# A change to a kernel

A Trainium2 kernel in raw Bass. Each change is traced through the code before it is run; then its result is given, and at the end why.

## The inputs

From the reference program:

~~~python
D_MODEL = 2048
BATCH = 1
SEQ = 256
DEPTH = 1
GRID_W = 64
N_META = 16
EPS = 1e-6
NEG_INF = -1e30
NA_HEADS = 8
NA_HEAD_DIM = 128
NA_WIN_ROWS = 8
NA_WIN_COLS = 16
NA_COL_BLOCK = 16
NA_KEY_COLS = NA_COL_BLOCK + NA_WIN_COLS
MLA_HEADS = 8
MLA_Q_RANK = 512
MLA_KV_RANK = 256
MLA_NOPE_DIM = 128
MLA_ROPE_DIM = 64
MLA_V_DIM = 128
MLA_QK_DIM = MLA_NOPE_DIM + MLA_ROPE_DIM
ROPE_THETA = 10000.0
Q_BLOCK = 128
D_FF = 5632
CONV_W = 3
NA_WIDTH = NA_HEADS * NA_HEAD_DIM
MLA_WIDTH = MLA_HEADS * MLA_V_DIM
D_MIX = NA_WIDTH + MLA_WIDTH
IN_COLS = 3 * NA_WIDTH + MLA_Q_RANK + MLA_KV_RANK + MLA_ROPE_DIM
IN_SPLITS = [NA_WIDTH, 2 * NA_WIDTH, 3 * NA_WIDTH, 3 * NA_WIDTH + MLA_Q_RANK, 3 * NA_WIDTH + MLA_Q_RANK + MLA_KV_RANK]
CONV_WIDTH = 3
CONV_GROUPS = 8
D_CONV = D_MODEL // 2
HGRN_HEADS = 8
HGRN_DK = 128
HGRN_DV = (D_MODEL // 2) // HGRN_HEADS
D_HGRN_K = HGRN_HEADS * HGRN_DK
D_HGRN_V = HGRN_HEADS * HGRN_DV
CHUNK = 64
N_MOD = 6
D_IN = sum(SPLITS)
def setup_inputs(seed=0):
    out = dict(first_inputs(seed))
    for name, value in second_inputs(seed + 1).items():
        if name != "x":
            out[name + "_2"] = value
    return out
def setup_inputs(seed=0):
    import zlib
    import numpy as np
    out = dict(_drawn_inputs(seed))
    spreads = {}
    factors = {'conv_b': 8.0,
     'b_ada_2': 3.462,
     'norm_mix_g_2': 8.0,
     'lb_param_2': 39.951,
     'gnorm_g_2': 200.0,
     'norm_ffn_g_2': 64.0,
     'norm_final_g_2': 21.337}
    for name, (base, spread) in spreads.items():
        noise = np.random.default_rng([zlib.crc32(name.encode()), seed]).standard_normal(out[name].shape)
        drawn = base * np.exp(spread * noise) if base else spread * noise
        out[name] = __import__('jax').numpy.asarray(drawn.astype(out[name].dtype))
    for name, factor in factors.items():
        out[name] = (out[name] * factor).astype(out[name].dtype)
    return out
~~~

## The kernel

This version passes the check below. Parts that the changes do not touch are left out, as marked.

~~~python
from contextlib import ExitStack
import numpy as np
import concourse.bass as bass
from concourse import mybir
F32 = mybir.dt.float32
F32R = mybir.dt.float32r
ALU = mybir.AluOpType
ACT = mybir.ActivationFunctionType
AX = mybir.AxisListType
P = 128
D = 2048
KD = D // P
# ... lines 13 to 53 left out
        rot[i, 32 + i] = 1.0
    put("rot", rot)
    inv = np.float32(10000.0) ** (-np.arange(0, 64, 2, dtype=np.float32) / np.float32(64))
    ang = np.arange(T, dtype=np.float32)[None, :] * inv[:, None]
    put("cos", np.concatenate([np.cos(ang), np.cos(ang)], 0).astype(np.float32))
    put("sin", np.concatenate([np.sin(ang), np.sin(ang)], 0).astype(np.float32))
    qc = np.arange(P) % GRID
    start = np.clip(qc - WIN // 2, 0, GRID - WIN)
    kc = np.arange(SEQ) % GRID
    ok = (kc[None, :] >= start[:, None]) & (kc[None, :] < start[:, None] + WIN)
    put("namask", np.where(ok, 0.0, NEG).astype(np.float32))
    put("eps", np.full((P, 1), EPS, np.float32))
    return out
def level_masks():
    s = np.arange(P)[:, None]
    t = np.arange(P)[None, :]
    masks = [(s == t)]
    for m in LEVELS:
        masks.append((s // (2 * m) == t // (2 * m)) & ((s // m) % 2 == 0) & ((t // m) % 2 == 1))
# ... lines 73 to 78 stand in the diff
NGC = 3
X0, XQ, XKV, XB, XHID, XOC, XOH = "x", "q", "kv", "b", "hid", "oc", "oh"
PAIR = [(0, 128), (128, 128)]
Q0 = META - 2
QT = [(META, P), (META + P, P), (Q0, META - Q0)]
KT = [(META, P), (META + P, P), (0, META)]
class Gemm:
    def __init__(self, operand, t0, t1, tiles, banks):
        self.operand, self.t0, self.t1, self.tiles, self.banks = operand, t0, t1, tiles, banks
        self.slabs, self.use, self.done = [], [], 0
def make_plan():
    slabs, gemms, order = [], {}, []
    uses = [0] * 4
    parity = [0]
    def add(key, w, k0, nk, c0, ncols, operand, t0, t1, tiles=PAIR, banks=None):
        if banks is None:
            banks = ([0, 1], [2, 3])[parity[0]]
            parity[0] ^= 1
        banks = banks[:len(tiles)]
# ... lines 98 to 109 left out
    for g in range(2):
        add(("cq", g), "w_in", 0, 16, 3072 + 256 * g, 256, X0, Q0, T)
    add(("ckv", 0), "w_in", 0, 16, 3584, 256, X0, 0, T)
    add(("kpe", 0), "w_in", 0, 16, 3840, 64, X0, 0, T, [(0, 64)])
# ... lines 114 to 156 left out
    def start(self, name, gen, slow=False, front=False):
        self.named[name] = gen
        self.pumps[gen] = 0
        queue = self.slow if slow else self.quick
        queue.insert(0 if front else len(queue), gen)
# ... lines 162 to 191 left out
def pause(n):
    for _ in range(n):
        yield
# ... lines 195 to 210 left out
N_IN, N_CQ, N_CKV, N_B, N_A, N_FFN1, N_MIX2, N_FFN2 = range(8)
PAIR_BASE = {N_IN: 0, N_CQ: 8, N_CKV: 10}
# ... lines 213 to 220 left out
def build(nc, A, out):
    ctx = ExitStack()
    with ctx:
# ... lines 224 to 263 left out
        kpe = sb("kpe", [64, T])
        kpe2 = sb("kpe2", [64, T])
        shared = cursor[0]
        cq = sb("cq", [P, 4, T])
        ckv = sb("ckv", [P, 2, T])
# ... lines 269 to 333 left out
        def norm_src(n, i):
            if n == N_CQ:
                return cq[:, i, Q0:T]
            if n == N_CKV:
                return ckv[:, i, :]
# ... lines 339 to 361 left out
        def last_use(key, j):
            g = GEMMS[key]
            return s_bank[g.banks[j]], g.use[j]
# ... lines 365 to 452 left out
        def tensor_program(pe):
            lanes = Lanes()
            ada_done = [0]
            def gemm(key, ready=None, hold=False):
                g = GEMMS[key]
                x = OPERAND[g.operand]
                n = g.t1 - g.t0
                for j, b in enumerate(g.banks):
                    if g.use[j] > 1:
                        pe.wait_ge(s_bank[b], g.use[j] - 1)
                for i in g.slabs:
                    _, _, k0, nk, _, ncols = SLABS[i]
                    last = i == g.slabs[-1]
                    h = wh[i % NS][:, 0:nk * ncols].rearrange("p (c n) -> p c n", c=nk)
                    l = wl[i % NS][:, 0:nk * ncols].rearrange("p (c n) -> p c n", c=nk)
                    for c in range(nk):
                        k = k0 + c
                        if c == 0:
                            pe.wait_ge(s_lo, 2 * i + 1)
                        if c == nk // 2:
                            pe.wait_ge(s_lo, 2 * i + 2)
                        if ready is not None:
                            ready(k)
                        end = last and c == nk - 1
                        for j, (o, w) in enumerate(g.tiles):
                            dst = ps[g.banks[j]][0:w, 0:n]
                            pe.matmul(dst, h[:, c, o:o + w], x[:, 0, k, g.t0:g.t1], start=(k == 0), stop=False)
                            pe.matmul(dst, h[:, c, o:o + w], x[:, 1, k, g.t0:g.t1], start=False, stop=False)
                            m = pe.matmul(dst, l[:, c, o:o + w], x[:, 0, k, g.t0:g.t1], start=False, stop=end)
                            if c == nk - 1 and j == len(g.tiles) - 1:
                                m.then_inc(s_slab, 1)
                        if c in ticks(nk) and not (hold and last):
                            lanes.pump(c == nk - 1 or c == nk // 2 - 1)
# ... lines 486 to 520 left out
                pairs = NORM_CHUNKS[n] // 2
                bufs = pair_bufs(n)
                m = T - NORM_T0[n]
                if n:
                    pe.wait_ge(s_rs, n)
                for i in range(pairs):
                    pe.wait_ge(s_pd, PAIR_BASE[n] + i + 1)
                    pe.matmul(PX[2][:, 0:m], ones, bufs[i % len(bufs)][0][:, 0:m], start=(i == 0), stop=(i == pairs - 1)).then_inc(s_pp, 1)
            def square_sums(n):
                m = T - (NORM_T0[n] if n < 8 else 16)
                who = "b" if n == N_B else "a"
                count, bufs, bank = SQ_COUNT[n], sq_bufs(n), PX[2]
                pe.wait_ge(s_rs, n)
                if n == N_B:
                    pe.wait_ge(s_sq[who], SQ_ACT[n] + count - 1)
                pe.wait_ge(s_sp[who], SQ_POOL[n] + count - 3)
                pe.matmul(bank[:, 0:m], ones, sq_acc(n)[:, 0:m], start=True, stop=False)
                pe.wait_ge(s_sq[who], SQ_ACT[n] + count - 1)
                pe.matmul(bank[:, 0:m], ones, bufs[(count - 3) % len(bufs)][:, 0:m], start=False, stop=False)
# ... lines 540 to 549 stand in the diff
                yield from pause(2)
                pe.wait_ge(s_kr, 1)
                pe.matmul(PX[1][0:64, 0:T], C("rot", 64, 64), kpe[:, :], start=True, stop=True).then_inc(s_krp, 1)
            def finish(n, *after):
                while lanes.running(*after):
                    yield
                yield from pause(2)
                square_sums(n)
                yield
# ... lines 559 to 565 stand in the diff
                    if k == 15:
                        pe.wait_ge(s_acc, i + 1)
                        if g:
                            pe.wait_ge(s_mod, g)
                        for j in range(4):
                            m = pe.transpose(PX[3][:, 128 * j:128 * j + 128], ada_acc[:, 128 * j:128 * j + 128], ident)
                        m.then_inc(s_apm, 1)
                        yield
                        ada_done[0] = g + 1
            def mod_until(g):
                while ada_done[0] < g:
                    lanes.pump()
            def rstds(lane):
                bank, k2, q2 = PX[lane], lane_r[lane], lane_p[lane]
                pe.matmul(bank[:, 0:T], ones, k2[:, :], start=True, stop=True)
                for j, (t, _) in enumerate(QT):
                    m = pe.matmul(bank[:, 400 + j:401 + j], q2[:, t:t + P], ones[:, 0:1], start=True, stop=True)
                m.then_inc(s_lpe[lane], 1)
            def attend(lane, ACT_EV, DVE_EV, n, v, qk, keys_of):
# ... lines 585 to 637 left out
                yield from attend(lane, MLA_ACT, MLA_DVE, n, v, [(q, k), (qr, kr)], lambda j: T)
            def na(j, p):
                lane, n = j, p
                q, k, v = sets_of(2 * p + j, j)
                yield from pause(PAUSES[4])
                if n == 0:
                    pe.wait_ge(s_kr, 4)
                pe.wait_ge(s_lact[lane], event(NA_ACT, "a3", n))
                rstds(lane)
                yield MORE
                yield MORE
                yield MORE
                yield from pause(PAUSES[5])
                pe.wait_ge(s_lact[lane], event(NA_ACT, "sq", n))
                yield from attend(lane, NA_ACT, NA_DVE, n, v, [(q, k)], keys_na)
            pe.wait_ge(s_cst, 16)
            pair_sums(N_IN)
            x_in = normed(N_IN)
# ... lines 656 to 663 stand in the diff
                if o[0] == "m":
                    lanes.drain("latent", "key_rope")
                    gemm_by_head(("qup", p), normed(N_CQ) if p == 0 else None)
                    lanes.reach(LAST_SCORES, "mla0", "mla1")
                    gemm_by_head(("kvup", p), normed(N_CKV) if p == 0 else None)
                    lanes.drain("mla0", "mla1")
                    lanes.start("mla1", mla(1, p), front=True)
                    lanes.start("mla0", mla(0, p), front=True)
                    if p == 3:
                        lanes.start("fin_b", finish(N_B, "mla0", "mla1"))
                    continue
                n = "qkv".index(o[0])
                gemm(("na", p, n))
                if o[0] == "v":
                    lanes.drain("na0", "na1")
                    lanes.start("na1", na(1, p), front=True)
                    lanes.start("na0", na(0, p), front=True)
            lanes.start("fin_a", finish(N_A, "na0", "na1"))
# ... lines 682 to 702 left out
            def hgrn(p):
# ... lines 704 to 707 left out
                for j in range(2):
                    pe.wait_ge(*last_use(("i", p), j))
# ... lines 710 to 718 left out
                for lv in range(8):
                    bank = (bA, bB)[lv % 2]
                    q, k = (hq, hk) if lv == 0 else (hQs[lv % 2], hKs[lv % 2])
                    if lv == 0:
                        for j in range(2):
                            pe.wait_ge(*last_use(("q", p), j))
# ... lines 725 to 792 left out
        def gpsimd_program(pool):
            lanes = Lanes()
            ada_done = [0]
            def gemm(key, hold=False):
                for i in GEMMS[key].slabs:
                    nk = SLABS[i][3]
                    last = i == GEMMS[key].slabs[-1]
                    for c in sorted(ticks(nk)):
                        if not (hold and last):
                            lanes.pump(c == nk - 1 or c == nk // 2 - 1)
            def norm_lows(n):
                t0 = NORM_T0[n]
                m = T - t0
                bufs = nx_bufs(n)
                for i in range(1, NORM_CHUNKS[n], 2):
                    if NORM_SHIFT[n]:
                        pool.wait_ge(s_ny, NORM_Y[n] + i // 2 + 1)
                    else:
                        pool.wait_ge(s_nh, NORM_X[n] + i + 1)
                    pool.tensor_tensor(NORM_DST[n][:, 1, i, t0:T], bufs[i % len(bufs)][:, 0:m],
                                       NORM_DST[n][:, 0, i, t0:T].bitcast(F32), ALU.subtract).then_inc(s_nlp, 1)
                    if i % 4 == 3:
                        yield
            def squares(n, i):
                who = "b" if n == N_B else "a"
                count, bufs = SQ_COUNT[n], sq_bufs(n)
                m = T - (NORM_T0[n] if n < 8 else 16)
                if 1 <= i < count - 2:
                    pool.wait_ge(s_sq[who], SQ_ACT[n] + i + 1)
                    if i > 1:
                        pool.wait_ge(s_sp[who], SQ_POOL[n] + i - 1)
# ... lines 824 to 833 stand in the diff
                    yield
                yield from pause(2)
                yield
                yield from norm_lows(n)
            def attend():
                yield MORE
                yield from pause(PAUSES[0])
                for j in range(3):
                    for _ in range(5):
                        yield MORE
                    yield from pause(PAUSES[1] if j < 2 else PAUSES[2])
                    yield MORE
                    yield from pause(PAUSES[3])
                    yield MORE
                    yield MORE
            def mla(j, p):
                lane, n = 2 + j, p
                q2, k2 = lane_p[lane][0:64, Q0:T], lane_r[lane][0:64, :]
                pool.wait_ge(s_lact[lane], event(MLA_ACT, "a2", n))
# ... lines 853 to 862 left out
            def na(j, p):
                pool.wait_ge(s_bias[j], 96 * (p + 1))
                pool.tensor_tensor(na_bias[j][:, :, META:T], na_bias[j][:, :, META:T],
                                   C("namask", 256).unsqueeze(1).to_broadcast([P, 2, 256]), ALU.add).then_inc(s_nab[j], 1)
                yield from pause(PAUSES[4])
                for _ in range(3):
                    yield MORE
                yield from pause(PAUSES[5])
                yield from attend()
                squares(N_A, 2 * p + j)
            def ada():
                w = A["w_ada_2"].rearrange("(c p) n -> p c n", p=P)
                def fetch(i):
                    g, k = divmod(i, 16)
                    if i >= NADA:
                        pool.wait_ge(s_acc, i - NADA + 1)
                    pool.dma_start(ada_raw[i % NADA][:, :], w[:, k, 512 * g:512 * g + 512]).then_inc(s_ada[i % NADA], 16)
                for lane in range(4):
# ... lines 881 to 887 stand in the diff
                        fetch(i + AHEAD)
                    yield
                    if k == 15:
                        yield
                        ada_done[0] = g + 1
            def mod_until(g):
                while ada_done[0] < g:
                    lanes.pump()
            pool.memset(small[:, 251:252], 1.0).then_inc(s_one, 1)
            for h in range(HEADS):
# ... lines 898 to 906 stand in the diff
                if o[0] == "m":
                    lanes.drain("latent")
                    gemm(("qup", p))
                    lanes.reach(LAST_SCORES, "mla0", "mla1")
                    gemm(("kvup", p))
                    lanes.drain("mla0", "mla1")
                    lanes.start("mla1", mla(1, p), front=True)
                    lanes.start("mla0", mla(0, p), front=True)
                    if p == 3:
                        lanes.start("fin_b", finish(N_B, "mla0", "mla1"))
                    continue
                gemm(("na", p, "qkv".index(o[0])))
                if o[0] == "v":
                    lanes.drain("na0", "na1")
                    lanes.start("na1", na(1, p), front=True)
                    lanes.start("na0", na(0, p), front=True)
            lanes.start("fin_a", finish(N_A, "na0", "na1"))
            lanes.drain("fin_b")
# ... lines 925 to 984 left out
            for q in range(4):
                x = H[:, 4 * q + 1, 16:T]
                pool.wait_ge(s_rr, 9)
                pool.wait_ge(*last_use((2, "down", 1, 2 * q), 1))
                pool.tensor_tensor(x, x, rstd[:, 0:SEQ], ALU.mult).then_inc(s_fp, 1)
        def scalar_program(act):
# ... lines 991 to 1003 left out
            def gemm(key, hold=False):
                for i in GEMMS[key].slabs:
                    nk = SLABS[i][3]
                    held = hold and i == GEMMS[key].slabs[-1]
                    split(2 * (i + 1) if held else 2 * (i + 2) + 1)
                    for c in range(nk):
                        if held:
                            continue
                        if c in ticks(nk):
                            lanes.pump(c == nk - 1 or c == nk // 2 - 1)
                        if c == nk // 2 - 1:
                            split(2 * (i + 3))
# ... lines 1016 to 1022 left out
                    evicted = 1
                for c in range(nk):
                    if c == nk - 1:
                        if not lanes.reached(LAST_SCORES, *held):
                            lanes.pump()
                            lanes.reach(LAST_SCORES, *held)
                            c = nk
                        for head in range(evicted, 2):
                            evict(head)
                    if c < nk and c in ticks(nk):
                        lanes.pump(c == nk - 1 or c == nk // 2 - 1)
                    if c == nk // 2 - 1:
                        split(2 * (i + 3))
                lanes.reach(LAST_SCORES, *held)
            def ready_sqrt():
                act.activation(small[:, 250:251], small[:, 251:252], ACT.Sqrt)
            def pair_squares(n):
                bufs = pair_bufs(n)
                m = T - NORM_T0[n]
# ... lines 1042 to 1047 stand in the diff
            def root(n):
                m = T - (NORM_T0[n] if n < 8 else 16)
                if n in PAIR_BASE:
                    act.wait_ge(s_pp, PAIR_BASE[n] + NORM_CHUNKS[n] // 2)
                else:
                    act.wait_ge(s_ss, SQ_ORDER.index(n) + 1)
                if n:
                    act.wait_ge(s_nx, NORM_X[n])
                act.activation(rstd[:, 0:m], PX[2][:, 0:m], ACT.Sqrt, bias=eps, scale=1.0 / (NORM_D[n] if n < 8 else D)).then_inc(s_rs, 1)
            def norm_his(n, slab_done):
                t0 = NORM_T0[n]
                m = T - t0
                count = NORM_CHUNKS[n]
                if slab_done:
                    act.wait_ge(s_slab, slab_done)
                def shifted(i):
                    if NORM_SHIFT[n] and i % 2:
                        x = nx_bufs(n)[i % len(nx_bufs(n))][:, 0:m]
                        act.activation(x, x, ACT.Identity, bias=norm_shift(n, i)).then_inc(s_ny, 1)
# ... lines 1067 to 1076 left out
                    else:
                        act.activation(h, x, ACT.Copy).then_inc(s_nh, 1)
                    if i >= 2:
                        shifted(i - 2)
                    if i == 11 and n > N_A:
                        split(halves[0] + 2)
                    if i % 4 == 3:
                        yield
                shifted(count - 2)
                shifted(count - 1)
            def squares(n, i, src, source_sem, value):
                who = "b" if n == N_B else "a"
                count, bufs = SQ_COUNT[n], sq_bufs(n)
                m = T - (NORM_T0[n] if n < 8 else 16)
                act.wait_ge(source_sem, value)
                if i == 0:
                    act.activation(sq_acc(n)[:, 0:m], src, ACT.Square).then_inc(s_sq[who], 1)
                else:
                    if i > len(bufs):
# ... lines 1096 to 1107 stand in the diff
            def finish(n, slab_done, *after):
                while lanes.running(*after):
                    yield
                yield from pause(2)
                root(n)
                yield
                yield from norm_his(n, slab_done)
            def evac(key, j, w, dst, part=0):
                if part:
                    act.wait_ge(s_part, part)
                else:
                    act.wait_ge(s_slab, done(key))
                s, use = last_use(key, j)
                act.activation(dst, ps[GEMMS[key].banks[j]][0:w, 0:GEMMS[key].t1 - GEMMS[key].t0], ACT.Copy).then_inc(s, 1)
            def attend(lane, PE_EV, DVE_EV, n, dst, keys_of):
                bank, pb, ptb, pt2, vt, cc = PX[lane], lane_p[lane], lane_pt[lane], lane_r[lane], lane_vt[lane], lane_c[lane]
                rq = cc[:, 4:7]
                yield MORE
                act.wait_ge(s_lpe[lane], event(PE_EV, "vt", n))
# ... lines 1127 to 1160 left out
            def mla(j, p):
                lane, n, head = 2 + j, p, 2 * p + j
                sqa, sqb = lane_p[lane], lane_pt[lane][0:64, :, :].rearrange("p a b -> p (a b)")[:, 0:T]
                for dst, src, key, b in ((sqa[:, Q0:T], mla_q[j][:, Q0:T], "qup", 2 * j), (sqb[:, Q0:T], mla_qr[j][0:64, Q0:T], "qup", 2 * j + 1),
                                         (lane_r[lane][:, :], mla_k[j][:, :], "kvup", 2 * j)):
                    act.wait_ge(*last_use((key, p), b))
# ... lines 1167 to 1174 left out
            def na(j, p):
# ... lines 1176 to 1179 left out
                act.wait_ge(*last_use(("na", p, 0), j))
                act.activation(lane_p[lane][:, Q0:T], q[:, Q0:T], ACT.Square).then_inc(s_lact[lane], 1)
                act.wait_ge(*last_use(("na", p, 1), j))
                act.activation(lane_r[lane][:, :], k[:, :], ACT.Square).then_inc(s_lact[lane], 1)
                yield from pause(PAUSES[4])
                yield from rstds(lane, NA_PE, n, 128)
                yield MORE
                yield from pause(PAUSES[5])
                yield from attend(lane, NA_PE, NA_DVE, n, out_a[:, head, Q0:T], keys_na)
                squares(N_A, head, out_a[:, head, Q0:T], s_lact[lane], event(NA_ACT, "out", n))
            act.dma_start(vec[:, :], A["vecs"]).then_inc(s_vec, 16)
            act.dma_start(cst[:, :], A["consts"]).then_inc(s_cst, 16)
            act.wait_ge(s_one, 1)
            ready_sqrt()
            pair_squares(N_IN)
            split(1)
            act.wait_ge(s_cst, 16)
            root(N_IN)
            emit(norm_his(N_IN, 0))
            for g in range(2):
                gemm(("cq", g))
                for j in range(2):
                    evac(("cq", g), j, P, cq[:, 2 * g + j, Q0:T])
# ... lines 1203 to 1215 stand in the diff
                    lanes.drain("latent")
                    def query_out(j):
                        if p == 0 and j == 0:
                            act.wait_ge(s_nx, NORM_X[N_CKV + 1])
                        if p:
                            act.wait_ge(s_lpe[2 + j], event(MLA_PE, "s2", p - 1))
                        part = 0 if j else 2 * p + 1
                        evac(("qup", p), 2 * j, P, mla_q[j][:, Q0:T], part)
                        evac(("qup", p), 2 * j + 1, 64, mla_qr[j][0:64, Q0:T], part)
                    def key_value_out(j):
                        part = 0 if j else 2 * p + 2
                        evac(("kvup", p), 2 * j, P, mla_k[j][:, :], part)
                        evac(("kvup", p), 2 * j + 1, P, mla_v[j][:, :], part)
                    gemm_by_head(("qup", p), query_out, ("mla0", "mla1"))
                    gemm_by_head(("kvup", p), key_value_out)
                    lanes.drain("mla0", "mla1")
                    lanes.start("mla1", mla(1, p), front=True)
                    lanes.start("mla0", mla(0, p), front=True)
# ... lines 1234 to 1253 left out
            for g in range(8):
                gemm(("outa", g), hold=(g == 7))
                for j in range(2):
                    squares(N_FFN1, 2 * g + j, H[:, 2 * g + j, 14:T], *last_use(("outa", g), j))
            ready_sqrt()
            def ffn(b):
                gc_use = 2 * HALF * (b - 1)
                for f in range(2):
                    for g in range(HALF // 2):
                        gate, up = (b, "gate", f, g), (b, "up", f, g)
                        first_use = gc_use + HALF * f + 2 * g
                        def silu():
                            yield
                            for j in range(2):
                                act.wait_ge(*last_use(gate, j))
# ... lines 1269 to 1272 left out
                        for j in range(2):
# ... lines 1274 to 1280 left out
                            else:
                                s, _ = last_use(gate, j)
# ... lines 1283 to 1287 left out
                        for j in range(2):
                            u = first_use + j
                            act.wait_ge(*last_use(up, j))
# ... lines 1291 to 1293 left out
                    for g in range(8):
                        gemm((b, "down", f, g), hold=(f == 1 and g == 7))
                        for j in range(2):
                            if f == 1:
                                c = 2 * g + j
                                squares(N_MIX2 if b == 1 else 8, c, H[:, c, 16:T], *last_use((b, "down", 1, g), j))
# ... lines 1300 to 1333 left out
            for p in range(4):
                for n in "qfig":
# ... lines 1336 to 1340 left out
                    for j in range(2):
                        src, dst = ps[GEMMS[key].banks[j]][:, 0:SEQ], set_of(p)[n][:, j, :]
                        s, _ = last_use(key, j)
# ... lines 1344 to 1351 left out
            for p in range(4):
# ... lines 1353 to 1356 left out
                for j in range(2):
                    s, _ = last_use(("ac", p), j)
                    act.activation(cu[:, j, :], ps[GEMMS[("ac", p)].banks[j]][:, 0:SEQ], ACT.Copy).then_inc(s, 1)
                gemm(("ax", p))
                for j in range(2):
                    act.wait_ge(*last_use(("ax", p), j))
# ... lines 1363 to 1366 left out
                for j in range(2):
                    act.wait_ge(*last_use(("ab", p), j))
# ... lines 1369 to 1376 left out
            for gs in [(g,) for g in range(6)] + [(6, 7)]:
                for g in gs:
                    if g >= 2:
                        act.wait_ge(s_mg, 2 * (g - 2) + 2)
                    for n, buf in zip(("ga", "gb"), sgbuf[g % 2]):
# ... lines 1382 to 1386 left out
                        for j in range(2):
                            s, _ = last_use(key, j)
# ... lines 1389 to 1399 left out
            for g in range(8):
                gemm(("wo", g), hold=(g == 7))
                for j in range(2):
                    squares(N_FFN2, 2 * g + j, H[:, 2 * g + j, 16:T], *last_use(("wo", g), j))
# ... lines 1404 to 1415 left out
        def vector_program(dve):
# ... lines 1417 to 1427 left out
            def gemm(key, hold=False):
                for i in GEMMS[key].slabs:
                    nk = SLABS[i][3]
                    held = hold and i == GEMMS[key].slabs[-1]
                    split(2 * (i + 1) if held else 2 * (i + 2) + 1)
                    for c in range(nk):
                        if held:
                            continue
                        if c in ticks(nk):
                            lanes.pump(c == nk - 1 or c == nk // 2 - 1)
                        if c == nk // 2 - 1:
                            split(2 * (i + 3))
            def pair_squares(n):
                bufs = pair_bufs(n)
                m = T - NORM_T0[n]
                pairs = NORM_CHUNKS[n] // 2
                def add(i):
                    x, x1 = bufs[i % len(bufs)]
                    dve.wait_ge(s_pa, PAIR_BASE[n] + i + 1)
                    dve.wait_ge(s_pm, PAIR_BASE[n] + i + 1)
                    dve.tensor_tensor(x[:, 0:m], x[:, 0:m], x1[:, 0:m], ALU.add).then_inc(s_pd, 1)
                for i in range(pairs):
# ... lines 1450 to 1455 stand in the diff
                    if i:
                        add(i - 1)
                add(pairs - 1)
            def reciprocal(n):
                m = T - (NORM_T0[n] if n < 8 else 16)
                dve.wait_ge(s_rs, n + 1)
                dve.reciprocal(rstd[:, 0:m], rstd[:, 0:m]).then_inc(s_rr, 1)
            def norm_scales(n):
                t0 = NORM_T0[n]
                m = T - t0
                count = NORM_CHUNKS[n]
                def low(i):
                    x = nx_bufs(n)[i % len(nx_bufs(n))][:, 0:m]
                    h, l = NORM_DST[n][:, 0, i, t0:T], NORM_DST[n][:, 1, i, t0:T]
                    dve.wait_ge(s_nh, NORM_X[n] + i + 1)
                    if NORM_SHIFT[n]:
                        dve.scalar_tensor_tensor(out=l, in0=x, scalar=norm_shift(n, i), in1=h.bitcast(F32), op0=ALU.add, op1=ALU.subtract).then_inc(s_nlv, 1)
                    else:
# ... lines 1474 to 1477 left out
                    dve.wait_ge(s_nlv, NORM_HALF[n])
                for i in range(count):
                    if n == N_IN and i == 3:
                        split(2)
                    if n == N_IN and i in (6, 11):
                        split(halves[0] + 2)
                    old = i - len(nx_bufs(n))
                    if old >= 0 and old % 2:
                        dve.wait_ge(s_nlp, NORM_HALF[n] + old // 2 + 1)
                    elif old >= 0:
                        dve.wait_ge(s_nlv, NORM_HALF[n] + old // 2 + 1)
                    x = nx_bufs(n)[i % len(nx_bufs(n))][:, 0:m]
                    dve.scalar_tensor_tensor(out=x, in0=norm_src(n, i), scalar=norm_gain(n, i), in1=rstd[:, 0:m], op0=ALU.mult, op1=ALU.mult).then_inc(s_nx, 1)
                    if i >= 2 and i % 2 == 0:
                        low(i - 2)
                    if i == 11 and n > N_A:
                        split(halves[0] + 2)
                    if i % 4 == 3:
# ... lines 1496 to 1507 stand in the diff
            def finish(n, *after):
                while lanes.running(*after):
                    yield
                yield from pause(2)
                reciprocal(n)
                yield
                yield from norm_scales(n)
            def key_rope():
                dve.wait_ge(s_kp2, 1)
                dve.tensor_scalar(kpe[:, :], kpe[:, :], vec[0:64, VEC["mk_g"] + 1:VEC["mk_g"] + 2], None, ALU.mult).then_inc(s_kr, 1)
                yield from pause(2)
                dve.wait_ge(s_krp, 1)
                dve.tensor_tensor(lane_r[1][0:64, 0:T], PX[1][0:64, 0:T], sin, ALU.mult).then_inc(s_kr, 1)
                dve.tensor_tensor(kpe[:, :], kpe[:, :], cos, ALU.mult).then_inc(s_kr, 1)
                dve.wait_ge(s_kr, 3)
                dve.tensor_tensor(kpe[:, :], kpe[:, :], lane_r[1][0:64, 0:T], ALU.add).then_inc(s_kr, 1)
            def attend(lane, PE_EV, ACT_EV, DVE_EV, n, bias, keys_of):
                bank, pb, cc = PX[lane], lane_p[lane], lane_c[lane]
# ... lines 1526 to 1564 left out
            def mla(j, p):
# ... lines 1566 to 1574 left out
                dve.tensor_tensor(kr[:, :], kpe[:, :], r[0:64, :], ALU.mult).then_inc(s_ldve[lane], 1)
                yield from pause(PAUSES[5])
                dve.wait_ge(s_lpe[lane], event(MLA_PE, "rope", n))
                dve.tensor_tensor(sqa[0:64, Q0:T], PX[lane][0:64, 0:T - Q0], sin[:, Q0:T], ALU.mult).then_inc(s_ldve[lane], 1)
                dve.tensor_tensor(qr, qr, cos[:, Q0:T], ALU.mult).then_inc(s_ldve[lane], 1)
                dve.wait_ge(s_ldve[lane], event(MLA_DVE, "rc", n))
                dve.tensor_tensor(qr, qr, sqa[0:64, Q0:T], ALU.add).then_inc(s_ldve[lane], 1)
                yield from pause(PAUSES[6])
                yield from attend(lane, MLA_PE, MLA_ACT, MLA_DVE, n, None, lambda j: T)
            def na(j, p):
                lane, n = j, p
                q, k, v = sets_of(2 * p + j, j)
                bias = na_bias[j]
                def bias_of(t):
                    return bias[:, t, :] if t < 2 else bias[0:META - Q0, 0, 0:META]
                yield from pause(PAUSES[4])
                yield from rstds(lane, NA_ACT, n)
                dve.wait_ge(s_ldve[lane], event(NA_DVE, "rq", n))
                dve.scalar_tensor_tensor(out=k[:, :], in0=k[:, :], scalar=gq[:, 5:6], in1=lane_r[lane][:, :], op0=ALU.mult, op1=ALU.mult).then_inc(s_ldve[lane], 1)
                yield from pause(PAUSES[5])
# ... lines 1595 to 1601 stand in the diff
                    dve.wait_ge(s_ada[i % NADA], 16 * (i // NADA + 1))
                    if k == 0:
                        if g:
                            dve.wait_ge(s_apm, g)
                        dve.tensor_scalar(ada_acc[:, :], r, s, None, ALU.mult).then_inc(s_acc, 1)
                    else:
                        dve.wait_ge(s_acc, i)
                        dve.scalar_tensor_tensor(out=ada_acc[:, :], in0=r, scalar=s, in1=ada_acc[:, :], op0=ALU.mult, op1=ALU.add).then_inc(s_acc, 1)
                    yield
                    if k == 15:
                        yield
                        dve.wait_ge(s_apm, g + 1)
                        x = mod[:, 4 * g:4 * g + 4]
                        dve.tensor_reduce(x, PX[3][:, :].rearrange("p (a b) -> p a b", a=4), AX.X, ALU.add).then_inc(s_asum, 1)
                        dve.wait_ge(s_asum, g + 1)
                        dve.tensor_tensor(x, x, V("b_ada", 4 * g, 4), ALU.add).then_inc(s_mod, 1)
                        ada_done[0] = g + 1
            def mod_until(g):
                while ada_done[0] < g:
                    lanes.pump()
            gains = [0]
            def gain_of(k, name, groups):
                dst = one_sc[:, 16 * k:16 * k + 16]
                dve.wait_ge(s_mod, groups)
                dve.tensor_scalar(dst, mod[:, 16 + 48 * k:32 + 48 * k], 1.0, None, ALU.add).then_inc(s_gain, 1)
                dve.wait_ge(s_gain, gains[0] + 1)
                dve.tensor_tensor(dst, dst, V(name, 0, 16), ALU.mult).then_inc(s_gain, 1)
                gains[0] += 2
            def residual(key, j, c, t0, scale=None, old=None):
                s, use = last_use(key, j)
                new = ps[GEMMS[key].banks[j]][:, 0:T - t0]
                dst = H[:, c, t0:T]
                old = dst if old is None else old
                if scale is None:
                    dve.tensor_tensor(dst, new, old, ALU.add).then_inc(s, 1)
                else:
                    dve.scalar_tensor_tensor(out=dst, in0=new, scalar=scale, in1=old, op0=ALU.mult, op1=ALU.add).then_inc(s, 1)
            dve.wait_ge(s_vec, 16)
            pair_squares(N_IN)
# ... lines 1641 to 1648 stand in the diff
            dve.tensor_tensor(gq[:, 4:5], gq[:, 0:1], V("mk_g"), ALU.mult).then_inc(s_gq, 1)
# ... lines 1650 to 1656 stand in the diff
                if o[0] == "m":
                    lanes.drain("latent", "key_rope")
                    if p == 0:
                        dve.wait_ge(s_kr, 4)
                        dve.wait_ge(s_nx, NORM_X[N_CKV + 1])
                        for x in mla_qr + mla_kr:
                            dve.memset(x[64:P, :], 0.0).then_inc(s_pad, 1)
                    gemm(("qup", p))
                    lanes.reach(LAST_SCORES, "mla0", "mla1")
                    gemm(("kvup", p))
                    lanes.drain("mla0", "mla1")
                    lanes.start("mla1", mla(1, p), front=True)
                    lanes.start("mla0", mla(0, p), front=True)
                    if p == 3:
                        lanes.start("fin_b", finish(N_B, "mla0", "mla1"))
                    continue
                gemm(("na", p, "qkv".index(o[0])))
                if o[0] == "v":
# ... lines 1675 to 1694 left out
            for g in range(8):
                gemm(("outb", g))
                dve.wait_ge(s_slab, done(("outb", g)))
                for j in range(2):
                    c = 2 * g + j
                    s, _ = last_use(("outb", g), j)
# ... lines 1701 to 1706 left out
            for g in range(8):
# ... lines 1708 to 1713 left out
                for j in range(2):
                    c = 2 * g + j
                    dve.wait_ge(*last_use(("outb", g), j))
                    residual(("outa", g), j, c, 14, old=h2[:, c, 14:T] if c < 8 else None)
            def ffn(b):
                gc_use = 2 * HALF * (b - 1)
                for f in range(2):
                    for g in range(HALF // 2):
# ... lines 1722 to 1724 left out
                        if b == 1:
                            for j in range(2):
# ... lines 1727 to 1729 left out
                                s, _ = last_use(gate, j)
# ... lines 1731 to 1736 left out
                        for j in range(2):
                            u = first_use + j
                            gc = gct[u % NGC]
                            s, _ = last_use(up, j)
                            if b == 1:
                                dve.wait_ge(s_silu, u + 1)
                            else:
                                dve.wait_ge(*last_use(gate, j))
# ... lines 1745 to 1747 left out
                    for g in range(8):
# ... lines 1749 to 1752 left out
                        for j in range(2):
                            c = 2 * g + j
                            if f == 1:
                                dve.wait_ge(*last_use((b, "down", 0, g), j))
# ... lines 1757 to 1769 left out
            def hgrn(p):
# ... lines 1771 to 1829 left out
                for j in range(2):
                    dve.wait_ge(*last_use(("g", p), j))
# ... lines 1832 to 1841 left out
            for p in range(4):
                for n in "qfig":
                    key = (n, p)
                    gemm(key)
                    for j in range(2):
                        d, src, c = set_of(p)[n][:, j, :], ps[GEMMS[key].banks[j]][:, 0:SEQ], 2 * p + j
                        s, use = last_use(key, j)
# ... lines 1849 to 1857 left out
            for p in range(4):
                gemm(("ac", p))
                gemm(("ax", p))
                for j in range(2):
                    c = 2 * p + j
                    u, y = cu[:, j, :], cy[:, j, :]
                    s, _ = last_use(("ax", p), j)
                    dve.wait_ge(s_slab, done(("ax", p)))
                    dve.wait_ge(*last_use(("ac", p), j))
# ... lines 1867 to 1873 left out
                for j in range(2):
                    c = 2 * p + j
                    y = cy[:, j, :]
                    s, _ = last_use(("ab", p), j)
# ... lines 1878 to 1891 left out
            for gs in [(g,) for g in range(6)] + [(6, 7)]:
# ... lines 1893 to 1897 left out
                for g in gs:
# ... lines 1899 to 1901 left out
                    for j in range(2):
                        c = 2 * g + j
                        s, _ = last_use(("ya", g), j)
                        dve.wait_ge(*last_use(("ga", g), j))
# ... lines 1906 to 1908 left out
                    for j in range(2):
                        c = 2 * g + j
                        s, use = last_use(("yb", g), j)
                        dve.wait_ge(*last_use(("gb", g), j))
# ... lines 1913 to 1937 left out
            for c in range(KD):
                if c % 4 != 1:
                    x = H[:, c, 16:T]
                    dve.wait_ge(*last_use((2, "down", 1, c // 2), c % 2))
# ... lines 1942 to 1982 left out
~~~

## The check

Each version is built for the chip and then run in the instruction-level simulator with its race detector on. The run must end, and the outputs must be finite and agree with the reference within bounds. A version can fail by a data race, a semaphore race, a deadlock, NaN or inf, wrong values, a read of memory that it has not written, or a refusal by the build. The simulator fills memory that was never written with NaN and refuses most reads of bytes that still belong to an earlier tile.

## Change 1, to the kernel above

~~~diff
--- before.py
+++ after.py
@@ -73,6 +73,7 @@
     return np.concatenate(masks, 1).astype(np.float32)
 NR, NS = 3, 3
 NADA, AHEAD = 4, 3
+ADA_LEAD = 5
 MORE = "more"
 NXB = 3
 NSQ = 2
@@ -540,10 +541,9 @@
                 pe.wait_ge(s_sq[who], SQ_ACT[n] + count)
                 pe.matmul(bank[:, 0:m], ones, bufs[(count - 2) % len(bufs)][:, 0:m], start=False, stop=True).then_inc(s_ss, 1)
             def latent():
-                yield
+                yield from pause(2)
                 pair_sums(N_CQ)
-                yield
-                yield
+                yield from pause(3)
                 pair_sums(N_CKV)
                 yield
             def key_rope():
@@ -559,7 +559,7 @@
                 yield
                 yield
             def ada():
-                yield
+                yield from pause(ADA_LEAD)
                 for i in range(24 * 16):
                     g, k = divmod(i, 16)
                     yield
@@ -656,8 +656,8 @@
             gemm(("cq", 0), x_in)
             gemm(("cq", 1))
             gemm(("ckv", 0))
+            lanes.start("latent", latent())
             gemm(("kpe", 0))
-            lanes.start("latent", latent())
             lanes.start("key_rope", key_rope())
             for o in ORDER:
                 p = int(o[1])
@@ -824,10 +824,9 @@
                     acc = sq_acc(n)[:, 0:m]
                     pool.tensor_tensor(acc, acc, bufs[(i - 1) % len(bufs)][:, 0:m], ALU.add).then_inc(s_sp[who], 1)
             def latent():
-                yield
-                yield
+                yield from pause(4)
                 yield from norm_lows(N_CQ)
-                yield
+                yield from pause(2)
                 yield from norm_lows(N_CKV)
             def finish(n, *after):
                 while lanes.running(*after):
@@ -881,7 +880,7 @@
                     pool.wait_ge(s_lact[lane], event(NA_ACT, "out", 2) if lane < 2 else event(MLA_ACT, "out", 3))
                 for i in range(AHEAD):
                     fetch(i)
-                yield
+                yield from pause(ADA_LEAD)
                 for i in range(24 * 16):
                     g, k = divmod(i, 16)
                     if i + AHEAD < 24 * 16:
@@ -898,9 +897,10 @@
                 src = bass.AP(tensor=A["na_rpb"].tensor, offset=A["na_rpb"].offset + h * 465 + 4 * 31, ap=[[0, GRID], [1, ROW]])
                 pool.dma_start(spread[h].rearrange("(a b) -> a b", a=GRID), src).then_inc(s_spread, 16)
             emit(norm_lows(N_IN))
-            for key in (("cq", 0), ("cq", 1), ("ckv", 0), ("kpe", 0)):
+            for key in (("cq", 0), ("cq", 1), ("ckv", 0)):
                 gemm(key)
             lanes.start("latent", latent())
+            gemm(("kpe", 0))
             pool.wait_ge(s_cst, 16)
             for o in ORDER:
                 p = int(o[1])
@@ -1042,6 +1042,9 @@
                 for i in range(NORM_CHUNKS[n] // 2):
                     if n == N_IN:
                         act.wait_ge(s_h[2 * i // 4], 16)
+                    if n == N_CKV:
+                        for j in range(2):
+                            act.wait_ge(*last_use(("ckv", 0), j))
                     if i >= len(bufs):
                         act.wait_ge(s_pp, PAIR_BASE[n] + i - len(bufs) + 1)
                     act.activation(bufs[i % len(bufs)][0][:, 0:m], norm_src(n, 2 * i), ACT.Square).then_inc(s_pa, 1)
@@ -1096,12 +1099,13 @@
                         act.wait_ge(s_sp[who], SQ_POOL[n] + i - len(bufs))
                     act.activation(bufs[(i - 1) % len(bufs)][:, 0:m], src, ACT.Square).then_inc(s_sq[who], 1)
             def latent():
-                yield
                 pair_squares(N_CQ)
+                yield from pause(3)
                 root(N_CQ)
+                pair_squares(N_CKV)
                 yield
                 yield from norm_his(N_CQ, 0)
-                pair_squares(N_CKV)
+                yield
                 root(N_CKV)
                 yield
                 yield from norm_his(N_CKV, 0)
@@ -1203,13 +1207,13 @@
             gemm(("ckv", 0))
             for j in range(2):
                 evac(("ckv", 0), j, P, ckv[:, j, :])
+            lanes.start("latent", latent())
             gemm(("kpe", 0))
             evac(("kpe", 0), 0, 64, kpe[:, :])
             act.wait_ge(*last_use(("kpe", 0), 0))
             act.activation(kpe2[:, :], kpe[:, :], ACT.Square).then_inc(s_kp2, 1)
             act.wait_ge(s_vec, 16)
             act.activation(cact, V("c", 0, 16), ACT.Silu).then_inc(s_cact, 1)
-            lanes.start("latent", latent())
             for o in ORDER:
                 p = int(o[1])
                 if o[0] == "m":
@@ -1450,6 +1454,9 @@
                     c = norm_src(n, 2 * i + 1)
                     if n == N_IN:
                         dve.wait_ge(s_h[(2 * i + 1) // 4], 16)
+                    if n == N_CKV:
+                        for j in range(2):
+                            dve.wait_ge(*last_use(("ckv", 0), j))
                     if i >= len(bufs):
                         dve.wait_ge(s_pd, PAIR_BASE[n] + i - len(bufs) + 1)
                     dve.tensor_tensor(bufs[i % len(bufs)][1][:, 0:m], c, c, ALU.mult).then_inc(s_pm, 1)
@@ -1496,12 +1503,13 @@
                         yield
                 low(count - 2)
             def latent():
-                yield
                 pair_squares(N_CQ)
+                yield from pause(3)
                 reciprocal(N_CQ)
+                pair_squares(N_CKV)
                 yield
                 yield from norm_scales(N_CQ)
-                pair_squares(N_CKV)
+                yield
                 reciprocal(N_CKV)
                 yield
                 yield from norm_scales(N_CKV)
@@ -1595,7 +1603,7 @@
                 dve.wait_ge(s_nab[j], p + 1)
                 yield from attend(lane, NA_PE, NA_ACT, NA_DVE, n, bias_of, keys_na)
             def ada():
-                yield
+                yield from pause(ADA_LEAD)
                 for i in range(24 * 16):
                     g, k = divmod(i, 16)
                     s, r = cact[:, k:k + 1], ada_raw[i % NADA][:, :]
@@ -1641,8 +1649,10 @@
             split(1)
             reciprocal(N_IN)
             emit(norm_scales(N_IN))
-            for key in (("cq", 0), ("cq", 1), ("ckv", 0), ("kpe", 0)):
+            for key in (("cq", 0), ("cq", 1), ("ckv", 0)):
                 gemm(key)
+            lanes.start("latent", latent())
+            gemm(("kpe", 0))
             dve.tensor_scalar(gq[:, 0:2], V("mq_g", 0, 2), sc_m, None, ALU.mult).then_inc(s_gq, 1)
             dve.tensor_scalar(gq[:, 2:3], V("na_q_g"), sc_n, None, ALU.mult).then_inc(s_gq, 1)
             dve.wait_ge(s_gq, 2)
@@ -1650,7 +1660,6 @@
             dve.tensor_tensor(gq[:, 5:6], gq[:, 2:3], V("na_k_g"), ALU.mult).then_inc(s_gq, 1)
             dve.wait_ge(s_gq, 4)
             dve.wait_ge(s_cst, 16)
-            lanes.start("latent", latent())
             lanes.start("key_rope", key_rope())
             for o in ORDER:
                 p = int(o[1])
~~~

### Trace

1. Hunks in order.
 - Constants: `ADA_LEAD = 5` is added.
 - PE `latent`: `pause(2)`, `pair_sums(N_CQ)`, `pause(3)`, `pair_sums(N_CKV)`. These touch PX[2], s_pd, s_pp and s_rs.
 - PE `ada`: the first yield becomes `pause(ADA_LEAD)`.
 - PE main: `latent` starts before `gemm(("kpe", 0))`.
 - Pool `latent`: `pause(4)` and `pause(2)`. Pool `ada`: `pause(ADA_LEAD)`. Pool main: `latent` starts before kpe.
 - ACT `pair_squares`: for N_CKV, a wait on both ckv bank counts.
 - ACT `latent`: the leading yield goes, and `pair_squares(N_CKV)` moves ahead of `norm_his(N_CQ, 0)`. ACT main: the start moves ahead of kpe, its evacuation and its wait.
 - DVE `pair_squares`, `latent`, `ada` and main: the matching changes, with two ckv bank waits.

2. Banks and uses. `add` alternates [0,1] and [2,3]. Taking the four printed adds in sequence from parity 0, cq0 has 0,1; cq1 has 2,3; ckv has 0,1 (use 2); kpe has bank 2 only (use 2). The lines before these adds are left out, and a flipped start would swap the pairs without changing the relations. The slabs are taken as 0, 1, 2, 3.

3. Do the pauses keep the engines free of deadlock? Counting pumps from the start of the lane:
 - ACT and DVE square CQ at pump 1, and DVE gives s_pd.
 - PE sums CQ at pump 3 and gives s_pp = 10.
 - ACT runs `root(N_CQ)` at pump 4 (waits s_pp >= 10) and then squares CKV. DVE does the reciprocal at pump 4 (s_rs >= 2) and then squares CKV.
 - PE sums CKV at pump 6. ACT roots CKV at pump 7, after `norm_his(N_CQ)` spanning pumps 5 and 6.
 Every producer's pump is no later than its consumer's, and within pump 4 ACT's root precedes DVE's wait on it. No cycle appears in the printed lines.

4. PX[2] and rstd. `pair_sums(N_CKV)` starts with `pe.wait_ge(s_rs, n)`, n = 2, so the CQ root has read PX[2] before the overwrite. `root(N_CKV)` waits `s_nx` at NORM_X[2], so DVE has finished reading the CQ rstd. Both are closed by those waits.

5. Pair buffers now carry CKV squares before the CQ normalisation. Is a CQ square still being read? ACT reaches the CKV squares after `root(N_CQ)` waited s_pp >= 10, so all CQ sums are finished. DVE reaches them after s_rs >= 2, which follows. Whether pair buffers share bytes with `nx_bufs` stands in left-out lines. The old order put CKV squares after `norm_scales(N_CQ)` with no printed wait on Pool's lows, which argues against sharing without proving it.

6. Constants needed by the moved lane. ACT now runs `latent` before `act.wait_ge(s_vec, 16)`. `root` uses `eps` from the constants, and `act.wait_ge(s_cst, 16)` comes earlier. DVE's gains use vec, and `dve.wait_ge(s_vec, 16)` opens its main part. Pool's moved lane only runs `norm_lows`, which uses s_nh or s_ny. These close.

7. `ada`: all three engines that run it (PE, Pool, DVE) change one yield to `pause(5)`. The handshakes s_ada, s_acc and s_apm are untouched. `key_rope` still starts after kpe, on PX[1] and lane_r[1].

8. Waits removed from in front of the lane on ACT. Before the change ACT ran `act.wait_ge(*last_use(("kpe", 0), 0))`, a wait on its own kpe evacuation. ScalarE is described as a strict FIFO, so that count also stood behind the earlier cq and ckv evacuations. Now the first pump inside `gemm(("kpe", 0))` runs `pair_squares(N_CQ)` ahead of that wait.

9. The ckv reads. The new lines wait `last_use(("ckv", 0), j)` for both j before any CKV square, on both engines. The lost cover is restored for ckv. They carry the guard `if n == N_CKV`, so N_CQ gets none.

10. The CQ reads on ACT. `norm_src(N_CQ, 2 * i)` is cq[:, 0] for i = 0 and cq[:, 2] for i = 1. Both were written by ACT `evac`, which increments s_bank[0] and s_bank[2].
 - cq[:, 0]: PE's ckv gemm waits s_bank[0] >= 1, ACT's ckv evac waits for that slab, and this orders the read.
 - cq[:, 2]: s_bank[2] >= 1 is waited by PE only at the head of kpe. ACT waits for nothing from kpe before the first pump.

11. Might the buffer wait cover it? `if i >= len(bufs)` waits s_pp. With one buffer, DVE at i = 1 would wait s_pd >= 9 before issuing `add(0)`, which supplies it, and would hang. So there are at least two buffers, and CQ with two pairs never takes that branch. Pair i = 1 has no wait.

12. Might `split` cover it? Its body is left out. At the start of gemm kpe it runs `split(11)` for slab 5, whose slot needs slab 2 finished. Slab 2 implies s_bank[0] and s_bank[1] at 1, and says nothing of bank 2. No printed ACT wait supplies s_bank[2].

13. Is program order on ACT enough? The Trainium skill, in "VectorE: DVE Perf Modes", says a read after write on the same engine is not made safe by the pipeline flush, reports a stale ScalarE accumulator output as well, and says that AWS's compiler treats such a dependency as needing a semaphore. It also says one intervening DVE op removed the staleness measured there. Here the ckv evacuations stand between, so silicon would probably read good data. The kernel's own practice is stricter: `act.wait_ge(*last_use(("na", p, 0), j))` precedes a square of what ACT itself evacuated, and the new ckv waits do the same on ACT. A detector that orders by semaphore sees an uncovered pair.

14. The CQ reads on DVE, cq[:, 1] and cq[:, 3], cross engines. cq[:, 3] is ACT's bank 3 evacuation. No printed DVE wait names s_bank[3] before the first pump; only a wait inside DVE's left-out `split` on ACT's high halves could order it. The later `norm_scales(N_CQ)` follows s_pa waits in `add`, so it is ordered.

15. Weighing. Handshakes, PSUM reuse and constants hold. The fault met first is the CQ square of cq[:, 2] on ACT, now ahead of the kpe wait and given no bank wait, with cq[:, 3] on DVE as a second possible pair. The values would probably be right, so the forecast is a reported data race on cq. Left-out `split` lines are the main doubt.

Verdict before the run: it fails with a data race (chance of passing: 42 in 100).

### Result

The version failed with a data race.

~~~text
RaceCondition: Single-core race (core 0)
READ(cq_93) without proper synchronization with prior op WRITE(cq_93) which is Activation instruction #43, but this READ is only synchronized with Activation instructions through #42.
Prior Instruction I-25905 : ACT Activation wait:S[slab_multiplied]>=4 out=[dt.float32@cq_93_set+558:[[1088, 128], [1, 258]]] in=[dt.float32@ps2_set:[[512, 128], [1, 258]], 0, 1, 0] func=ActivationFunctionType.Copy  update:S[bank_read2]++1
Current Instruction I-25924 : ACT Activation out=[dt.float32@lp2_125_set:[[272, 128], [1, 258]]] in=[dt.float32@cq_93_set+558:[[1088, 128], [1, 258]], 0, 1, 0] func=ActivationFunctionType.Square  update:S[pair_act_squared]++1
~~~

## Trying a fix

Steps 10 and 15 found this fault. Activation #43 writes `cq[:, 2]` (offset 558 = 2 * 272 + 14) and raises bank_read2; the Square is covered only through #42. Both engines need the bank waits that `N_CKV` has, before each pair. Step 14's DVE read gets the same mend.

~~~diff
--- before.py
+++ after.py
@@ -1046,4 +1046,7 @@
                         for j in range(2):
                             act.wait_ge(*last_use(("ckv", 0), j))
+                    if n == N_CQ:
+                        for j in range(2):
+                            act.wait_ge(*last_use(("cq", i), j))
                     if i >= len(bufs):
                         act.wait_ge(s_pp, PAIR_BASE[n] + i - len(bufs) + 1)
@@ -1458,4 +1461,7 @@
                         for j in range(2):
                             dve.wait_ge(*last_use(("ckv", 0), j))
+                    if n == N_CQ:
+                        for j in range(2):
+                            dve.wait_ge(*last_use(("cq", i), j))
                     if i >= len(bufs):
                         dve.wait_ge(s_pd, PAIR_BASE[n] + i - len(bufs) + 1)
~~~

Pair `i` reads only the two chunks that gemm `("cq", i)` produced, and both are now waited for on each engine. The evacuations come before the lane starts and need nothing from it, so no cycle arises. Later increments of these banks follow the counted ones through the waits of PE. The remaining risk is that the early `N_CKV` squares meet a buffer shared in left-out lines. That is the main doubt, and it seems the smaller chance. Chance of passing: 80 in 100.

The patched version passed the check.

The run confirms that the pair on `cq` is gone and that no second fault shows; the version was not run on a chip. The waits are real ordering, so the patch cures the fault and keeps the early start. Each engine reads one chunk per pair but waits for both, so one wait of each two is extra order. "Both engines need the bank waits" is proven for ACT only: DVE's cover rests on a left-out `split`, and no run tested that hunk alone.

## Why change 1 failed

The rule that decides it is the detector's: on ScalarE a read after a write by the same engine needs a wait that covers the write's completion or an explicit drain, and program order does not supply it. In the passing kernel `act.wait_ge(*last_use(("kpe", 0), 0))` stood in front of `latent`. By waiting for bank 2's second increment it covered the first one too.

For this ACT pair harm on a chip is unclear. The Trainium skill, in "VectorE: DVE Perf Modes", reports stale same-engine reads without a semaphore between consecutive instructions, and here other activations stand between.

The trace in hindsight. The forecast was right. Steps 8 to 10 decided it: the kpe wait left behind, no guard for `N_CQ`, and cq[:, 2] uncovered while banks 0 and 1 are covered.

Step 2 is false where it says "The slabs are taken as 0, 1, 2, 3". The evacuation of `("cq", 1)` waits `slab_multiplied>=4`, so the two cq gemms use four slabs, 0 to 3, and ckv starts at 4. Step 12 inherits this in "split(11) for slab 5, whose slot needs slab 2": kpe's slab is not 3, so neither number holds, and slab 2 belongs to `("cq", 1)`. PE multiplies it without a bank wait, so "Slab 2 implies s_bank[0] and s_bank[1] at 1" is false too. Its conclusion stands for ACT, since the message shows no cover for that evacuation.

Step 14's DVE pair rested on a left-out `split`. It stays unproven: the patched version guards it, and no run tried the kernel with the ACT waits alone.

To carry over. When a block that reads a buffer is moved earlier past a wait, list every write that the wait covered, including same-engine writes through an earlier count of the same semaphore. Each of them that the moved block reads, and that no other wait or drain already orders, needs a completion wait, or for a same-engine write an explicit drain, before the moved read.
